# A change to a kernel

A Trainium2 kernel in raw Bass. Each change is traced through the code before it is run; then its result is given, and at the end why.

## The inputs

From the reference program:

~~~python
D_MODEL = 1024
BATCH = 1
SEQ = 512
DEPTH = 2
N_META = 16
D_MIX = D_MODEL
D_CONV = D_MIX // 2
CONV_WIDTH = 31
N_HEADS = 8
HEAD_DIM = 64
D_ATTN = N_HEADS * HEAD_DIM
N_IDX_HEADS = 8
IDX_DIM = 64
TOPK_MAX = 256
ROPE_THETA = 10000.0
Q_BLOCK = 64
POS_BLOCK = 128
LN_EPS = 1e-5
IDX_SCALE = IDX_DIM ** -0.5
IDX_W_SCALE = N_IDX_HEADS ** -0.5
DEEPNORM_ALPHA = (2.0 * DEPTH) ** 0.25
DEEPNORM_BETA = (8.0 * DEPTH) ** -0.25
IN_SIZES = [D_CONV, D_CONV, D_CONV, D_ATTN, D_ATTN, D_ATTN, D_ATTN,
            N_IDX_HEADS * IDX_DIM, IDX_DIM, N_IDX_HEADS]
D_IN = sum(IN_SIZES)
IN_SPLITS = [sum(IN_SIZES[:i + 1]) for i in range(len(IN_SIZES) - 1)]
DEPTH_2 = 1
GRID_W = 64
N_Q_HEADS = 8
N_KV_HEADS = 2
GQA_GROUP = N_Q_HEADS // N_KV_HEADS
ATTN_WIDTH = N_Q_HEADS * HEAD_DIM
KV_WIDTH = N_KV_HEADS * HEAD_DIM
Q_BLOCK_2 = 128
AXIAL_DIM = HEAD_DIM // 2
CHUNK = 128
N_GROUPS = 8
GMLP_WIDTH = 512
GROUP_DIM = GMLP_WIDTH // N_GROUPS
N_BRANCHES = 2
EPS = 1e-6
def setup_inputs(seed=0):
    out = dict(first_inputs(seed))
    for name, value in second_inputs(seed + 1).items():
        if name != "x":
            out[name + "_2"] = value
    return out
def setup_inputs(seed=0):
    import zlib
    import numpy as np
    out = dict(_drawn_inputs(seed))
    spreads = {}
    factors = {'conv_b': 8.0,
     'conv_ln_g': 8.0,
     'conv_ln_b': 8.0,
     'post_ln_g': 3.804,
     'post_ln_b': 3.414,
     'q_gain_2': 22.035,
     'k_gain_2': 8.0,
     'ln_v_gain_2': 23.06,
     'ln_v_bias_2': 57.509,
     'b_spatial_2': 22.08,
     'b_merge_2': 8.0}
    for name, (base, spread) in spreads.items():
        noise = np.random.default_rng([zlib.crc32(name.encode()), seed]).standard_normal(out[name].shape)
        drawn = base * np.exp(spread * noise) if base else spread * noise
        out[name] = __import__('jax').numpy.asarray(drawn.astype(out[name].dtype))
    for name, factor in factors.items():
        out[name] = (out[name] * factor).astype(out[name].dtype)
    return out
~~~

## The kernel

This version passes the check below. Parts that the changes do not touch are left out, as marked.

~~~python
from contextlib import ExitStack
import numpy as np
import concourse.bass as bass
from concourse import mybir
ALU = mybir.AluOpType
ACT = mybir.ActivationFunctionType
F32 = mybir.dt.float32
F32R = mybir.dt.float32r
BF16 = mybir.dt.bfloat16
P = 128
D = 1024
KD = D // P
SEQ = 512
META = 16
L = META + SEQ
PAD = 30
TAP_COUNT = PAD + 1
DC = 512
CT = DC // P
HEADS = 8
HD = 64
# ... lines 22 to 28 left out
IDX_W_SCALE = HEADS ** -0.5
# ... lines 30 to 33 left out
GD = DC // GROUPS
START = [0, 16, 144, 272, 400]
SIZE = [16, 128, 128, 128, 128]
END = [s + n for s, n in zip(START, SIZE)]
# ... lines 38 to 54 left out
def weight_stream():
# ... lines 56 to 90 left out
    for l in range(DEPTH):
        conv_input(l, 0)
        pairs(l, "qi")
        blocks.append(((l, "ki", 0), KD * (HD + HEADS), (l, "ki", 0)))
# ... lines 95 to 108 left out
    for c in range(0, 2 * KD, 2):
        blocks.append(((l, "gm", c), BLOCK, (l, "gm", c + 1)))
        uses.extend([(l, "gm", c), (l, "gm", c + 1)])
# ... lines 112 to 132 left out
def attention_items(l):
    return [(t, hd) for t in query_tiles(l) for hd in range(HEADS)]
# ... lines 135 to 170 left out
def attention_extras(l):
    tiles = list(query_tiles(l))
    n = len(attention_items(l))
    todo = {engine: [[] for _ in range(n)] for engine in ("pe", "act", "dve_middle", "dve", "pool")}
    for i, gate in enumerate(GATES_AHEAD):
        todo["dve"][i].append(gate)
    for i, gate in GATES_AT[l]:
        todo["pe"][i].append(gate)
        todo["act"][i].append(gate)
        todo["dve"][i + 1].append(gate)
    for i, first in enumerate(range(TAPS_AHEAD, len(TAPS), TAPS_PER_ITEM)):
        todo["dve"][i].append(("taps", first, first + TAPS_PER_ITEM))
    for t, i, forth, back in CONV_AT[l]:
        todo["pe"][i].append(("fwd", t, forth))
        todo["dve"][i + 1].append(("stats", t))
        todo["pool"][i + 1].append(("deviation", "conv", t))
        todo["dve"][i + 2].append(("norm", t))
        todo["pe"][i + 3].append(("back", t, back))
        todo["act"][i + 3].append(("affine", t))
        todo["dve"][i + 5].append(("y", "conv", t))
        todo["act"][i + 5].append(("hi", "conv", t))
        todo["pool"][i + 5].append(("lo", "conv", t))
    for j, t in enumerate(tiles[:-1]):
        i = (j + 1) * HEADS + 1
        todo["dve_middle"][i].append(("y", "attn", t))
        todo["act"][i].append(("hi", "attn", t))
        todo["pool"][i + 1].append(("lo", "attn", t))
    for i, key in SPLITS_AT[l]:
        for half in range(2):
            todo["act"][i + half].append(("split", NUMBER[(l, *key)], half))
        todo["pool"][i + 1].append(("weights", NUMBER[(l, *key)]))
    for i, part, t, buf in OUTPUT_AT[l]:
        todo["pe"][i].append(("wo", part, t, buf))
        todo["dve"][i + 1].append(("residual", part, t))
    for t, i in POST_AT[l]:
        todo["dve"][i].append(("aggregate", t))
        todo["pool"][i].append(("deviation", "post", t))
        todo["dve"][i + 1].append(("post", t))
        if l == DEPTH - 1:
            todo["act"][i + 1].append(("square", t))
            todo["pool"][i + 1].append(("input", t))
    todo["pe"][OUTPUT_CONV_AT[l]].append(("wo conv", 0))
    return todo
# ... lines 214 to 220 left out
        self.sem = sem
        self.counted = counted
        self.steps = {}
    def mark(self, step):
        assert step not in self.steps, step
        self.steps[step] = len(self.steps) + 1
        return self.sem
    def at(self, step):
        if self.counted is None:
            return 1
        return self.counted[step]
def build(nc, io, counted):
    with ExitStack() as ctx:
# ... lines 234 to 265 left out
        widx = sb("w_idx", [P, 4, HEADS])
# ... lines 267 to 302 left out
        SC_AT = where[0]
        score = sb("score", [P, SCORES])
        pt = [sb(f"probs_t{i}", [P, 640], at=SC_AT + 2560 * i) for i in range(2)]
# ... lines 306 to 318 left out
        v2 = sb("v2", [P, 4, 2 * HD])
        k2_hi = sb("k2_hi", [P, 2, SEQ], F32R)
        TABLES_AT = where[0]
# ... lines 322 to 334 left out
        pt2 = [sb(f"probs2_t{i}", [P, SEQ], at=TABLES_AT + 2048 * (1 + i)) for i in range(2)]
# ... lines 336 to 374 left out
        psum_full = signal("psum_full")
        act_took = signal("act_took")
# ... lines 377 to 402 left out
        def taken(use):
            if use[1] in ("O", "O2"):
                return y_made.sem, y_made.at((use[0], "attn", use[2]))
            by = dve_took if use[1] in TAKEN_BY_DVE else act_took
# ... lines 407 to 409 left out
        items2 = [(t, hd) for t in range(4) for hd in range(HEADS)]
        block = ctx.enter_context(nc.Block())
        @block.sync
        def _(sp):
            def load_weights(n):
                key, width, _ = BLOCKS[n]
                if n >= RING:
                    sp.wait_ge(psum_full.sem, psum_full.at(BLOCKS[n - RING][2]))
# ... lines 418 to 424 left out
            def load_post_ln(l):
                sp.wait_ge(psum_full.sem, psum_full.at((l, "fwd", 4)))
                sp.dma_start(ln_g[:, :], row(io["post_ln_g"][l], D)).then_inc(ln_loaded, 16)
                sp.dma_start(ln_b[:, :], row(io["post_ln_b"][l], D)).then_inc(ln_loaded, 16)
            def load_block2():
                sp.wait_ge(psum_full.sem, psum_full.at((DEPTH - 1, "fwd", 4)))
                for dst, src in (
# ... lines 432 to 434 left out
                ):
                    sp.dma_start(dst, src).then_inc(block2_loaded, 16)
                sp.dma_start(gain[:, :], row(io["norm_gain_2"][0], D)).then_inc(gain_loaded, 16)
            def load_mix():
                sp.wait_ge(normed.sem, normed.at((DEPTH - 1, "h", 4)))
                for dst, src in (
# ... lines 441 to 443 left out
                ):
                    sp.dma_start(dst, src).then_inc(mix_loaded, 16)
# ... lines 446 to 450 left out
            for dst, src in ((vec[:, :], io["vectors"]), (cos[:, :], io["rope_cos"]),
                             (sin[:, :], io["rope_sin"]), (ident[:, :], io["identity"])):
                sp.dma_start(dst, src).then_inc(consts_loaded, 16)
            for n in range(2, len(BLOCKS)):
                key = BLOCKS[n][0]
                if key == (0, "v", 0):
                    sp.dma_start(h[0:META, 0, :], io["meta_tokens"]).then_inc(h_loaded, 16)
# ... lines 458 to 471 left out
        def _(act):
# ... lines 473 to 486 left out
            def full(use):
                act.wait_ge(psum_full.sem, psum_full.at(use))
# ... lines 489 to 503 left out
            def take_channels(l, name, c):
                use = (l, name, c)
                first = META if l and name in ("q", "qi") else 0
                ps, _ = halves(use, first)
                if name == "a":
                    if l == 1:
                        act.wait_ge(tap_done.sem, tap_done.at((0, c, TAP_COUNT - 1)))
                    act.activation(pair(u[:, c, PAD:PAD + L]), ps, ACT.Copy, scale=0.5).then_inc(act_took.mark(use), 1)
                elif name == "g":
                    buf = shift_buffer(use)
                    act.activation(pair(buf[:, :]), ps, ACT.Tanh, scale=0.5).then_inc(act_took.mark(use), 1)
                else:
# ... lines 516 to 518 left out
                    if name == "q" and c == 0:
                        act.wait_ge(score_added.sem, score_added.at((l, HEADS - 1, 1)))
# ... lines 521 to 525 left out
                    got.then_inc(act_took.mark(use), 1)
                if (name, c) not in BESIDE_INDEX:
                    next_blocks(use)
            def take_index_keys(l):
# ... lines 530 to 532 left out
                if l == 1:
                    act.wait_ge(psum_full.sem, psum_full.at((0, "idx", HEADS - 1, 4)))
                act.activation(pair(ki[0:HD, :]), ps[0:HD], ACT.Copy)
                act.activation(pair(wit[HD:HD + HEADS, :]), ps[HD:HD + HEADS], ACT.Copy)
# ... lines 537 to 539 left out
                got.then_inc(act_took.mark(use), 1)
                next_blocks(use)
            def index_weights(l):
                use = (l, "wT", 0)
                ps = full(use)
                act.activation(widx[:, :, :], ps[:, 0, 0:4 * HEADS].rearrange("p (t x) -> p t x", t=4),
                               ACT.Copy, scale=IDX_W_SCALE).then_inc(act_took.mark(use), 1)
            def index_relu(l, first):
                for t, hd in [(t, first + odd) for t in INDEX_ORDER for odd in range(2)]:
# ... lines 549 to 553 left out
                    if END[t] <= 512:
                        src, dst = ps[:, 0, 0:END[t]], relu[n % 8][:, 0:END[t]]
                    else:
                        src, dst = ps[:, 0:2, 0:END[t] // 2], pair(relu[n % 8][:, 0:END[t]])
                    act.activation(dst, src, ACT.Relu, scale=IDX_SCALE).then_inc(act_took.mark(use), 1)
            def gate_tanh(l, name, c, half):
                use = (l, name, c, half)
                a, b = column_halves(META if l else 0)[half]
# ... lines 562 to 565 left out
            def take_v(l, t):
                use = (l, "v", t)
                ps = full(use)
                act.activation(v[0:SIZE[t], t, :], ps[0:SIZE[t], 0, :], ACT.Copy).then_inc(act_took.mark(use), 1)
# ... lines 570 to 577 left out
            def take_probs_t(l, i):
                t, hd = items[l][i]
                n = SIZE[t]
                use = (l, "PT", t, hd)
                act.wait_ge(psum_full.sem, psum_full.at(use))
                dst = pt[i % 2]
                if t == 0:
                    act.activation(dst[0:META, 0:n], bank["A"][0:META, 0, 0:n], ACT.Copy).then_inc(act_took.mark(use), 1)
                elif t < 4:
                    act.activation(dst[:, 0:t * P + n], bank["A"][:, 0, 0:t * P + n], ACT.Copy) \
                        .then_inc(act_took.mark(use), 1)
                else:
                    act.activation(dst[:, 0:t * P], bank["A"][:, 0, 0:t * P], ACT.Copy)
                    act.activation(dst[0:META, SEQ:SEQ + n], bank["B"][0:META, 1, 0:n], ACT.Copy) \
                        .then_inc(act_took.mark(use), 1)
# ... lines 593 to 598 left out
            def conv_affine(l, t):
# ... lines 600 to 608 left out
                got.then_inc(act_took.mark(use), 1)
                act.wait_ge(act_took.sem, act_took.at(use))
# ... lines 611 to 643 left out
            for l in range(DEPTH):
# ... lines 645 to 670 left out
                todo = extras[l]["act"]
                n = len(items[l])
                exps(l, 0)
                for i in range(n):
# ... lines 675 to 677 left out
                    for op in todo[i]:
# ... lines 679 to 706 left out
            def take_rows(name, t):
                use = (2, name, t)
                ps = full(use)
                if name == "q":
                    act.activation(qrow[t][:, 0:8, :], ps[:, 0, :].rearrange("p (h d) -> p h d", d=HD), ACT.Copy) \
                        .then_inc(act_took.mark(use), 1)
                elif name == "kv":
                    act.activation(qrow[t][:, 8:10, :], ps[:, 0, 0:P].rearrange("p (h d) -> p h d", d=HD), ACT.Copy)
                    act.activation(v2[:, t, :], ps[:, 0, P:2 * P], ACT.Copy).then_inc(act_took.mark(use), 1)
                elif name == "vin":
                    act.activation(vv[:, t, :], ps[:, 0, :], ACT.Gelu_apprx_tanh).then_inc(act_took.mark(use), 1)
                elif name == "u":
                    act.activation(ug[:, t, :], ps[:, 0, :], ACT.Gelu_apprx_tanh).then_inc(act_took.mark(use), 1)
                else:
                    act.activation(sgb[t][:, :], ps[:, 0, :], ACT.Silu).then_inc(act_took.mark(use), 1)
                next_blocks(use)
            def take_gates(name, c):
                use = (2, name, c)
                ps = full(use)
                if name == "ga":
                    act.activation(sga[:, c, :], ps[:, 0, :], ACT.Silu).then_inc(act_took.mark(use), 1)
                else:
                    if c == 0:
                        act.wait_ge(normed.sem, normed.at((2, "ug", 3)))
                    act.activation(tg[:, c, :], ps[:, 0, :], ACT.Tanh, scale=0.5, bias=bmerge[:, c:c + 1]) \
                        .then_inc(act_took.mark(use), 1)
            def take_qk_t(t):
# ... lines 734 to 737 left out
                for odd in range(2):
                    part = slice(HD * odd, HD * odd + HD)
                    act.activation(q2[t // 2][part, :, t % 2, odd, :],
                                   ps[part, 0, :].rearrange("p (c n) -> p c n", n=P), ACT.Copy)
                for g in range(2):
                    for s in range(2):
                        got = act.activation(k2_hi[HD * s:HD * s + HD, g, P * t:P * t + P],
                                             ps[HD * g:HD * g + HD, 1, 0:P], ACT.Copy)
                got.then_inc(hi_made.mark(use), 1)
            def exps2(i):
                t, hd = items2[i]
                use = (2, "S2", t, hd)
                act.wait_ge(rsum_made.sem, rsum_made.at((2, "max", i)))
                act.activation(e2[i % 3][:, :], psum(use)[:, 0, :], ACT.Exp, bias=nmax[:, i % 4:i % 4 + 1],
                               accum_out=psums[:, i % 4:i % 4 + 1]).then_inc(act_took.mark(use), 1)
            def take_probs2_t(i):
                t, hd = items2[i]
# ... lines 755 to 761 stand in the diff
                if part == "gm":
                    ps = full((2, "gmT", t))
                    act.activation(mlp_hi[:, :, c0:c1], ps[:, 0, :].rearrange("p (c n) -> p c n", n=P), ACT.Copy) \
                        .then_inc(hi_made.mark((2, "gm", t)), 1)
                else:
                    act.wait_ge(y_made.sem, y_made.at((2, "attn", t)))
                    act.activation(attn_hi[:, :, c0:c1], yt2[t % 2][:, :].rearrange("p (c n) -> p c n", n=P), ACT.Copy) \
                        .then_inc(hi_made.mark((2, "attn", t)), 1)
            def y2_hi(d):
                act.wait_ge(y_made.sem, y_made.at((2, "y", d)))
                act.activation(xhi[:, d, 0:SEQ], yt2[d % 2][:, :], ACT.Copy).then_inc(hi_made.mark((2, "y", d)), 1)
            for name in ("kv", "q"):
                for t in range(4):
                    take_rows(name, t)
            for name in ("vin", "u", "gb"):
                for t in range(4):
                    take_rows(name, t)
                    if name == "u":
                        take_qk_t(t)
            for c in range(CT):
                take_gates("ga", c)
                next_blocks((2, "ga", c))
            n, waiting = len(items2), []
            exps2(0)
            for i in range(n):
                if i + 1 < n:
                    exps2(i + 1)
                if i % 2 and i < 8:
                    part_hi("gm", i // 2)
                take_probs2_t(i)
                if i % 2 == 0:
                    take_gates("gm", i // 2)
                    waiting += [(m, half) for m in SPLIT_AT.get((2, "gm", i // 2), []) for half in range(2)]
                if i > 1 and i % HEADS == 1:
                    part_hi("attn", i // HEADS - 1)
                if waiting:
                    split_hi(*waiting.pop(0))
            assert not waiting
            part_hi("attn", 3)
            next_blocks((2, "yb", 0))
            for d in range(KD):
                if d == 4:
                    next_blocks((2, "ya", 3))
                    next_blocks((2, "yb", 4))
                y2_hi(d)
            next_blocks((2, "ya", 7))
            next_blocks((2, "wo", 0, 0))
            for t in range(4):
                act.wait_ge(dve_took.sem, dve_took.at((2, "wo", 1, t)))
                act.activation(tg[:, 2 * t:2 * t + 2, :], h[:, t + 1, :].rearrange("p (a b) -> p a b", a=2), ACT.Square,
                               accum_out=psums[:, t:t + 1]).then_inc(exp_made.mark(("out", t)), 1)
        @block.gpsimd
        def _(pool):
# ... lines 815 to 822 left out
            def reciprocal_deviation(step, src, n, rows, slot, scale, eps):
                pool.tensor_scalar(veps[0:rows, slot:slot + n], src, scale, eps, ALU.mult, ALU.add) \
# ... lines 825 to 843 left out
            pool.memset(mask[0:META, MASK0_AT:MASK0_AT + META], 0.0).then_inc(set_up.mark("mask"), 1)
            pool.wait_ge(set_up.sem, set_up.at("mask"))
            pool.affine_select(out=mask[0:META, MASK0_AT:MASK0_AT + META],
                               in_=mask[0:META, MASK0_AT:MASK0_AT + META], compare_op=ALU.is_ge, fill=HIDE,
                               base=0, pattern=[[-1, META]], channel_multiplier=1) \
# ... lines 849 to 852 left out
            for l in range(DEPTH):
                for use in USES[USES.index((l, "a", 0)):USES.index((l, "q", 0))]:
                    next_blocks(use)
                for t in INDEX_ORDER:
                    a = SCORE_AT[t] + START[t]
                    pool.wait_ge(score_added.sem, score_added.at((l, HEADS - 1, t)))
# ... lines 859 to 889 left out
            def unit_scale(name, t):
                h0, h1 = (0, HEADS) if name == "q" else (HEADS, HEADS + 2)
# ... lines 892 to 912 left out
            for c in range(2 * KD):
                next_blocks((2, "gm", c))
# ... lines 915 to 922 left out
        def _(pe):
# ... lines 924 to 944 left out
            def channel_weights(l, name, c):
                if name == "ki":
                    n, width, cols, at = NUMBER[(l, "ki", 0)], HD + HEADS, HD + HEADS, 0
# ... lines 948 to 951 left out
            def product(ps, w, cols, at, pieces):
                for kt in range(KD):
                    for wp, xp in PASSES:
                        for i, a, b in pieces:
                            mm = pe.matmul(ps[0:cols, i, 0:b - a], w[wp][:, kt, at:at + cols], x[xp][:, kt, a:b],
                                           start=(kt == 0 and wp + xp == 0), stop=(kt == KD - 1 and wp == 1))
                return mm
            def pieces_of(l, name):
                (a, m), (_, b) = column_halves(META if l and name in ("zc", "za", "q", "qi") else 0)
                return (0, a, m), (1, m, b)
            def channels(l, name, c, buf=None):
                use = (l, name, c)
                w, cols, at = channel_weights(l, name, c)
                pieces = ((0, META, L),) if l == 2 else pieces_of(l, name)
                ps = claim(use, buf or next_buf("AB"))
                product(ps, w, cols, at, pieces).then_inc(psum_full.mark(use), 1)
            def gate_half(l, name, c, half, buf):
# ... lines 969 to 972 left out
                product(ps, w, cols, at, ((0, a, b),)).then_inc(psum_full.mark(use), 1)
            def rows(use, first_block, act_parts, c0, n_blocks, width=DC, at=0, kts=4, waits=None, banks=None):
                ps = claim(use, *(banks or (next_buf("AB"),)))
                for half in range(n_blocks):
                    w = [part[:, :].rearrange("p (k c) -> p k c", k=kts) for part in weights(first_block + half)]
                    for kk in range(kts):
# ... lines 979 to 981 left out
                        for wp, xp in PASSES:
                            mm = pe.matmul(ps[:, 0, 0:width], act_parts[xp][:, kt, c0:c0 + P], w[wp][:, kk, at:at + width],
                                           start=(kt == 0 and wp + xp == 0), stop=(kt == KD - 1 and wp == 1))
                mm.then_inc(psum_full.mark(use), 1)
            def index_weights(l):
                use = (l, "wT", 0)
                ps = claim(use, next_buf("CD"))
                pe.wait_ge(act_took.sem, act_took.at((l, "ki", 0)))
                for t in MAIN:
                    mm = pe.transpose(ps[:, 0, (t - 1) * HEADS:t * HEADS], wit[HD:HD + HEADS, START[t]:END[t]],
                                      ident[HD:HD + HEADS, HD:HD + HEADS])
                mm.then_inc(psum_full.mark(use), 1)
            def logits(uses, banks, qs, ks_of, hd, t):
# ... lines 995 to 999 left out
                for i, (a, b) in enumerate(pieces):
                    for odd in range(2):
                        s = HD * odd
                        mm = pe.matmul(banks[odd][0:SIZE[t], i, 0:b - a], qs[s:s + HD, hd // 2, START[t]:END[t]],
                                       ks_of[s:s + HD, a:b], start=True, stop=True)
                        if i == len(pieces) - 1:
                            mm.then_inc(psum_full.mark(uses[odd]), 1)
            def index_scores(l, hd):
                pe.wait_ge(rope_made.sem, rope_made.at((l, "ki", "copy")))
                pe.wait_ge(rope_made.sem, rope_made.at((l, "qi", hd // 2)))
                for t in INDEX_ORDER:
                    uses = [(l, "idx", hd + odd, t) for odd in range(2)]
                    if t == 4:
                        banks = [claim(use, "CD"[odd]) for odd, use in enumerate(uses)]
                    else:
                        buf = {3: index_buf[0], 2: "C", 1: "D"}[t]
                        banks = [claim(use, buf, (odd,)) for odd, use in enumerate(uses)]
                    logits(uses, banks, qi, ki, hd, t)
            def attention_logits(l, i):
                t, hd = items[l][i]
                uses = [(l, "S", t, hd + odd) for odd in range(2)]
                banks = [claim(use, "CD"[odd], (0,) if t < 4 else (0, 1)) for odd, use in enumerate(uses)]
                logits(uses, banks, q, k[:, hd // 2, :], hd, t)
            def turn_probs(l, i):
                t, hd = items[l][i]
                n = SIZE[t]
                use = (l, "PT", t, hd)
                main = claim(use, "A", (0,))
                if t == 4:
                    claim(use, "B", (1,))
                pe.wait_ge(probs_made.sem, probs_made.at((l, i)))
                src = e[i % 4]
                for j in range(1, t + 1):
                    pe.transpose(main[:, 0, (j - 1) * P:(j - 1) * P + n], src[0:n, START[j]:END[j]], ident[0:n, 0:n])
                if t < 4:
                    meta = main[0:META, 0, t * P:t * P + n]
                else:
                    meta = bank["B"][0:META, 1, 0:n]
                pe.transpose(meta, src[0:n, 0:META], ident[0:n, 0:n]).then_inc(psum_full.mark(use), 1)
            def probs_times_v(l, i):
                t, hd = items[l][i]
# ... lines 1041 to 1056 stand in the diff
                ps = claim(use, buf, (1,))
                n = SIZE[t]
                for c in range(CT):
                    pe.wait_ge(tap_done.sem, tap_done.at((l, c, TAP_COUNT - 1)))
                    mm = pe.transpose(ps[0:n, 0, c * P:c * P + P], acc[:, c, START[t]:END[t]], ident[:, :])
                mm.then_inc(psum_full.mark(use), 1)
            def turn_conv_back(l, t, buf):
                use = (l, "back", t)
                ps = claim(use, buf, (1,))
                n = SIZE[t]
                pe.wait_ge(dve_took.sem, dve_took.at((l, "fwd", t)))
                for c in range(CT):
                    mm = pe.transpose(ps[:, 0, c * P:c * P + n], cnorm[t][0:n, c * P:c * P + P], ident[0:n, 0:n])
                mm.then_inc(psum_full.mark(use), 1)
            def turn_rows(l, t):
                use = (l, "xT", t)
# ... lines 1073 to 1075 left out
                src = h[0:n, t, :] if l == 0 else hn[t % 2][0:n, :]
                for kt in range(KD):
                    mm = pe.transpose(ps[:, kt // 4, kt % 4 * P:kt % 4 * P + n], src[:, kt * P:kt * P + P], ident[0:n, 0:n])
                mm.then_inc(psum_full.mark(use), 1)
            def output_half(l, n, half, t, ps):
# ... lines 1081 to 1084 left out
                for kk in range(4):
                    kt = half * 4 + kk
                    for wp, xp in PASSES:
                        mm = pe.matmul(ps, x[xp][:, kt, START[t]:START[t] + P], w[wp][:, kk, 0:DC],
                                       start=(kt == 0 and wp + xp == 0), stop=(kt == KD - 1 and wp == 1))
                return mm
            def output_rows(l, n, t, buf, bank_=1):
                use = (l, "wo", n, t)
                ps = claim(use, buf, (bank_,))[:, 0, :]
                mm = output_half(l, n, 0, t, ps)
                if (n, t) == (1, 3):
                    mm.then_inc(psum_full.mark((l, "wo", 1, 3, "conv")), 1)
                output_half(l, n, 1, t, ps).then_inc(psum_full.mark(use), 1)
            def output_conv(l, n):
                ps = claim((l, "wo", n, 4), OUTPUT_BANK[n], (1,))[:, 0, :]
                output_half(l, n, 0, 4, ps).then_inc(psum_full.mark((l, "wo", n, 4, "conv")), 1)
            def output_attn(l, n):
                output_half(l, n, 1, 4, bank[OUTPUT_BANK[n]][:, 1, :]).then_inc(psum_full.mark((l, "wo", n, 4)), 1)
            def x_ready(l, t):
                pe.wait_ge(dve_took.sem, dve_took.at((l, "xT", t)))
            for l in range(DEPTH):
                if l == 0:
# ... lines 1107 to 1110 left out
                    def term(c, kt, wp, xp):
                        for i, a, b in pieces:
                            mm = pe.matmul(banks[c][0:cols, i, 0:b - a], w[wp][:, kt, P * c:P * c + cols], x[xp][:, kt, a:b],
                                           start=(kt == 0 and wp + xp == 0), stop=(kt == KD - 1 and wp == 1))
                        return mm
# ... lines 1116 to 1122 left out
                    for c in (0, 1):
                        for kt in range(KD):
# ... lines 1125 to 1129 left out
                            mm = term(c, kt, 1, 0)
                        mm.then_inc(psum_full.mark(uses[c]), 1)
                    channels(0, "g", 0)
                else:
# ... lines 1134 to 1148 left out
                    for use, ps, w, cols, at, second in (started[0], started[2], started[1]):
                        product(ps, w, cols, at, (second,)).then_inc(psum_full.mark(use), 1)
# ... lines 1151 to 1153 left out
                channels(l, "ki", 0)
                beside, index_buf[0] = next_buf("AB"), "AB"[(turn["AB"] + 1) % 2]
                for i, (name, c) in enumerate(BESIDE_INDEX):
                    channels(l, name, c, buf=beside)
                    if i == 0:
                        index_weights(l)
                    index_scores(l, 2 * i)
                for name in ("q", "k"):
                    for c in range(CT):
                        channels(l, name, c)
                for t in TILES:
                    rows((l, "v", t), NUMBER[(l, "v", 0)], x, START[t], 2)
                todo = extras[l]["pe"]
                n = len(items[l])
                for gate, buf in zip(GATES_AHEAD, GATE_BANKS_AHEAD):
                    gate_half(l, *gate, buf)
# ... lines 1170 to 1179 stand in the diff
                        elif op[0] == "fwd":
                            turn_conv(l, *op[1:])
                        elif op[0] == "back":
                            turn_conv_back(l, *op[1:])
                        elif op[0] == "wo":
# ... lines 1185 to 1194 stand in the diff
                    turn_rows(l, 1)
                output_rows(l, 1, 3, "A", 0)
                if l < DEPTH - 1:
                    turn_rows(l, 0)
                    turn_rows(l, 1)
                output_attn(l, 0)
                turn_rows(l, 2)
                output_attn(l, 1)
            SPARE = "B", (1,)
            def merge_gate(c):
                use = (2, "gm", c)
                w, cols, at = channel_weights(2, "gm", c)
                ps = claim(use, *SPARE)
                product(ps, w, cols, at, ((0, META, L),)).then_inc(psum_full.mark(use), 1)
            def turn_qk(t):
                use = (2, "qkT", t)
                ps = claim(use, next_buf("CD"))
                pe.wait_ge(normed.sem, normed.at((2, "rope", t)))
                src = qrot[t][:, :, :].rearrange("p h d -> p (h d)")
                for c in range(5):
                    mm = pe.transpose(ps[:, c // 4, c % 4 * P:c % 4 * P + P], src[:, c * P:c * P + P], ident[:, :])
                mm.then_inc(psum_full.mark(use), 1)
            def mix_positions(pair_):
# ... lines 1218 to 1222 left out
                for i in range(2):
                    g = 2 * pair_ + i
                    mm = pe.matmul(ps[:, i, 0:4 * GD], wst[:, g, :], vv[:, :, g * GD:g * GD + GD], start=True, stop=True)
                mm.then_inc(psum_full.mark(use), 1)
            def turn_mlp(t):
# ... lines 1228 to 1231 left out
                for c in range(CT):
                    mm = pe.transpose(ps[:, 0, c * P:c * P + P], ug[:, t, c * P:c * P + P], ident[:, :])
                mm.then_inc(psum_full.mark(use), 1)
            def logits2(i):
                t, hd = items2[i]
                use = (2, "S2", t, hd)
                ps = claim(use, "CD"[i // 2 % 2], (i % 2,))
                rows_ = q2[t // 2][:, hd // 2, t % 2, hd % 2, :]
                pe.matmul(ps[:, 0, :], rows_, k2_hi[:, hd // 4, :], start=True, stop=False)
                pe.matmul(ps[:, 0, :], rows_, k2_lo[:, hd // 4, :], start=False, stop=True) \
                    .then_inc(psum_full.mark(use), 1)
            def turn_probs2(i):
                t, hd = items2[i]
                use = (2, "PT2", t, hd)
                ps = claim(use, "A", (i % 2,))
                pe.wait_ge(probs_made.sem, probs_made.at((2, i)))
                for j in range(4):
                    mm = pe.transpose(ps[:, 0, j * P:j * P + P], e2[i % 3][:, j * P:j * P + P], ident[:, :])
                mm.then_inc(psum_full.mark(use), 1)
# ... lines 1251 to 1262 stand in the diff
                w = [part[:, :].rearrange("p (k c) -> p k c", k=CT) for part in weights(n)]
                parts = (attn_hi, attn_lo) if name == "ya" else (mlp_hi, mlp_lo)
                ps = claim(use, buf or next_buf("AB"))
                for kt in range(CT):
                    for wp, xp in PASSES:
                        mm = pe.matmul(ps[:, 0, :], w[wp][:, kt, d % 4 * P:d % 4 * P + P], parts[xp][:, kt, :],
                                       start=(kt == 0 and wp + xp == 0), stop=(kt == CT - 1 and wp == 1))
                mm.then_inc(psum_full.mark(use), 1)
            for t in range(4):
                x_ready(1, t + 1)
                rows((2, "kv", t), NUMBER[(2, "kv", 0)], x, META + P * t, 1, 2 * P, 0, KD)
                if t < 2:
                    turn_rows(1, t + 3)
            for t in range(4):
                rows((2, "q", t), NUMBER[(2, "q", 0)], x, META + P * t, 2)
            for name in ("vin", "u", "gb"):
                for t in range(4):
                    rows((2, name, t), NUMBER[(2, name, 0)], x, META + P * t, 2)
                    if name == "u":
                        turn_qk(t)
            turn["CD"] = 1
            for c in range(CT):
# ... lines 1285 to 1303 stand in the diff
                branch("yb", d, None if d else "C")
                if d == 0:
                    for t in range(4):
                        pe.wait_ge(lo_made.sem, lo_made.at((2, "attn", t)))
                branch("ya", d)
            for half in range(2):
                for t in range(4):
                    def merged(kt):
                        pe.wait_ge(lo_made.sem, lo_made.at((2, "y", kt)))
                    rows((2, "wo", half, t), NUMBER[(2, "wo", half, 0)], x, P * t, 2,
                         waits=merged if half + t == 0 else None)
        @block.vector
        def _(dve):
            def full(use):
                dve.wait_ge(psum_full.sem, psum_full.at(use))
                return psum(use)
            def pair(ap):
                return ap.rearrange("p (a b) -> p a b", a=2)
            def gate_conv_input(l, c):
                buf = xs[SHIFT_AT[(l, "g", c)] % 4]
                dve.wait_ge(act_took.sem, act_took.at((l, "g", c)))
                dve.scalar_tensor_tensor(u[:, c, PAD:PAD + L], buf[:, :], 1.0, u[:, c, PAD:PAD + L],
                                         ALU.add, ALU.mult).then_inc(u_made.mark((l, c)), 1)
            def conv(l, first, last):
                x0 = META if l else 0
                for c, tap in TAPS[first:last]:
                    at = V_CONVW + (l * TAP_COUNT + tap) * CT + c
                    w = vec[:, at:at + 1]
                    src = u[:, c, tap + x0:tap + L]
                    dst = acc[:, c, x0:L]
                    if tap == 0:
                        dve.wait_ge(u_made.sem, u_made.at((l, c)))
                        b = vec[:, V_CONVB + l * CT + c:V_CONVB + l * CT + c + 1]
                        got = dve.tensor_scalar(dst, src, w, b, ALU.mult, ALU.add)
                    else:
                        dve.wait_ge(tap_done.sem, tap_done.at((l, c, tap - 1)))
                        got = dve.scalar_tensor_tensor(dst, src, w, dst, ALU.mult, ALU.add)
                    got.then_inc(tap_done.mark((l, c, tap)), 1)
            def rope(l, name, c):
                use = (l, name, c)
                first = META if l and name in ("q", "qi") else 0
# ... lines 1345 to 1347 left out
                dve.wait_ge(act_took.sem, act_took.at(use))
# ... lines 1349 to 1357 left out
            def add_scores(l, first):
                if first == 0:
                    dve.wait_ge(act_took.sem, act_took.at((l, "wT", 0)))
                for t, hd in [(t, first + odd) for t in INDEX_ORDER for odd in range(2)]:
                    dve.wait_ge(act_took.sem, act_took.at((l, "idx", hd, t)))
                    dst = score[:, SCORE_AT[t]:SCORE_AT[t] + END[t]]
                    src = relu[(hd * 4 + t - 1) % 8][:, 0:END[t]]
                    w = widx[:, t - 1, hd:hd + 1]
                    if hd == 0:
                        got = dve.tensor_scalar(dst, src, w, 0.0, ALU.mult, ALU.add)
                    else:
                        dve.wait_ge(score_added.sem, score_added.at((l, hd - 1, t)))
                        got = dve.scalar_tensor_tensor(dst, src, w, dst, ALU.mult, ALU.add)
# ... lines 1371 to 1384 left out
                        dve.wait_ge(topk_max.sem, topk_max.at((l, "cut")))
# ... lines 1386 to 1409 left out
            def masked_logits(l, i):
# ... lines 1411 to 1416 left out
                if i >= 4:
                    dve.wait_ge(psum_full.sem, psum_full.at((l, "PT", *items[l][i - 4])))
# ... lines 1419 to 1421 left out
                if END[t] <= 512:
                    src = ps[0:n, 0, 0:END[t]]
                else:
                    src, m, dst = ps[0:n, 0:2, 0:END[t] // 2], pair(m), pair(dst)
                dve.tensor_tensor_reduce(dst, src, m, -SCALE, 3.0e38, ALU.add, ALU.min,
# ... lines 1427 to 1436 left out
            def gate(l, name, c, half):
                use = (l, name, c, half)
                a, b = column_halves(META if l else 0)[half]
# ... lines 1440 to 1443 left out
            def y_part(l, part, t):
# ... lines 1445 to 1450 left out
                if part == "attn":
                    use = (l, "O", t)
                    ps = full(use)
                    _, middle = column_halves(META if l else 0)[0]
# ... lines 1455 to 1458 left out
                else:
# ... lines 1460 to 1464 left out
                    _, middle = column_halves(META if l else 0)[0]
# ... lines 1466 to 1496 left out
            def second_input(t):
                l = DEPTH - 1
                dve.wait_ge(normed.sem, normed.at((l, "h", t)))
                if t > 2:
                    dve.wait_ge(psum_full.sem, psum_full.at((l, "xT", t - 2)))
# ... lines 1502 to 1505 left out
            def x_lo(l, t):
# ... lines 1507 to 1509 left out
                src = psum(use)[:, :, :].rearrange("p a (k n) -> p (a k) n", n=P)[:, :, 0:n]
                dve.tensor_tensor(xlo[:, :, START[t]:END[t]], src, xhi[:, :, START[t]:END[t]].bitcast(F32),
# ... lines 1512 to 1528 left out
            for l in range(DEPTH):
# ... lines 1530 to 1543 left out
                todo = [("q", c) for c in range(CT)] + [("k", c) for c in range(CT)]
                def between(r):
                    if r > 1 and (r - 2) % 3 < 2 and todo:
                        rope(l, *todo.pop(0))
                topk(l, between)
                for name, c in todo:
                    rope(l, name, c)
                middle, todo = extras[l]["dve_middle"], extras[l]["dve"]
# ... lines 1552 to 1554 left out
                for i in range(n):
# ... lines 1556 to 1560 left out
                    for op in todo[i]:
# ... lines 1562 to 1620 left out
            def qk_squares(t, name):
                h0, h1 = (0, HEADS) if name == "q" else (HEADS, HEADS + 2)
                row, step = qrow[t][:, h0:h1, :], (2, name + "sq", t)
                dve.wait_ge(act_took.sem, act_took.at((2, "q" if name == "q" else "kv", t)))
# ... lines 1625 to 1652 left out
            def v_rows(t):
                step = (2, "v", t)
                row = vv[:, t, :]
                dve.wait_ge(act_took.sem, act_took.at((2, "vin", t)))
# ... lines 1657 to 1667 left out
            def qk_lo(t):
# ... lines 1669 to 1671 left out
                for odd in range(2):
                    part, other = slice(HD * odd, HD * odd + HD), slice(HD - HD * odd, P - HD * odd)
                    tile = q2[t // 2][:, :, t % 2, odd, :]
# ... lines 1675 to 1682 left out
            def u_rows(t):
                dve.wait_ge(act_took.sem, act_took.at((2, "gb", t)))
                dve.wait_ge(act_took.sem, act_took.at((2, "u", t)))
# ... lines 1686 to 1696 left out
            def mlp_low(t):
                use = (2, "gmT", t)
                dve.wait_ge(hi_made.sem, hi_made.at((2, "gm", t)))
                c0, c1 = P * t, P * t + P
                dve.tensor_tensor(mlp_lo[:, :, c0:c1], psum(use)[:, 0, :].rearrange("p (c n) -> p c n", n=P),
                                  mlp_hi[:, :, c0:c1].bitcast(F32), ALU.subtract).then_inc(dve_took.mark(use), 1)
            def max2(i):
                t, hd = items2[i]
                ps = full((2, "S2", t, hd))
                if i >= 4:
                    dve.wait_ge(act_took.sem, act_took.at((2, "S2", *items2[i - 4])))
                dve.tensor_reduce(nmax[:, i % 4:i % 4 + 1], ps[:, 0, :], mybir.AxisListType.X, ALU.max, negate=True) \
                    .then_inc(rsum_made.mark((2, "max", i)), 1)
            def normalise2(i):
                t, hd = items2[i]
                dve.wait_ge(act_took.sem, act_took.at((2, "S2", t, hd)))
# ... lines 1713 to 1716 left out
            def attn2_part(t):
                use = (2, "O2", t)
                dve.wait_ge(psum_full.sem, psum_full.at((2, "PV2", t, HEADS - 1)))
# ... lines 1720 to 1754 left out
            for t in range(4):
                qk_rows(t)
            for t in range(4):
                v_rows(t)
            for t in range(4):
                qk_lo(t)
            for t in range(4):
                u_rows(t)
            for pair_ in range(4):
                mlp_gate(pair_)
            n = len(items2)
            max2(0)
            max2(1)
            for i in range(n):
                normalise2(i)
                if i > 1 and i % HEADS == 1:
                    attn2_part(i // HEADS - 1)
                if i + 2 < n:
                    max2(i + 2)
                if i % 2 and i < 8:
                    mlp_low(i // 2)
                if i > 2 and i % HEADS == 2:
                    attn2_lo(i // HEADS - 1)
            attn2_part(3)
            attn2_lo(3)
            for d in range(KD):
                merge(d)
                if d:
                    merge_lo(d - 1)
            merge_lo(KD - 1)
            for t in range(4):
                last_residual(0, t)
            for t in range(4):
                last_residual(1, t)
                if t:
                    last_norm(t - 1)
            last_norm(3)
        out = {name: s.steps for name, s in signals.items()}
        out["psum"] = psum_of
# ... lines 1794 to 1817 left out
def pack_weights(i):
    sizes = [512, 512, 512, 512, 512, 512, 512, 512, 64, 8]
    names = ["a", "g", "zc", "q", "k", "v", "za", "qi", "ki", "wi"]
    at = dict(zip(names, np.cumsum([0] + sizes)))
    names2 = ["q", "kv", "ga", "u", "vin", "gb", "gm"]
    at2 = dict(zip(names2, np.cumsum([0, 512, 256, 512, 512, 512, 512])))
    out = np.empty((len(BLOCKS), P, BLOCK), np.asarray(i["w_in"]).dtype)
    for n, (key, _, _) in enumerate(BLOCKS):
        l, name, x = key[0], key[1], key[2]
        if l < DEPTH:
# ... lines 1828 to 1832 left out
            elif name == "ki":
                out[n] = column_block(w, at["ki"], HD + HEADS)
# ... lines 1835 to 1883 left out
~~~

## The check

Each version is built for the chip and then run in the instruction-level simulator with its race detector on. The run must end, and the outputs must be finite and agree with the reference within bounds. A version can fail by a data race, a semaphore race, a deadlock, NaN or inf, wrong values, a read of memory that it has not written, or a refusal by the build. The simulator fills memory that was never written with NaN and refuses most reads of bytes that still belong to an earlier tile.

## Change 1, to the kernel above

~~~diff
--- before.py
+++ after.py
@@ -755,7 +755,7 @@
                 use = (2, "PT2", t, hd)
                 ps = full(use)
                 if i >= 2:
-                    act.wait_ge(psum_full.sem, psum_full.at((2, "PV2", *items2[i - 2])))
+                    act.wait_ge(psum_full.sem, psum_full.at((2, "PV2", *items2[i - i % 2 - 1])))
                 act.activation(pt2[i % 2][:, :], ps[:, 0, :], ACT.Copy).then_inc(act_took.mark(use), 1)
             def part_hi(part, t):
                 c0, c1 = P * t, P * t + P
@@ -1041,16 +1041,18 @@
                 n = SIZE[t]
                 use = (l, "O", t)
                 ps = claim(use, "B", (0,)) if hd == 0 else bank["B"]
-                pe.wait_ge(act_took.sem, act_took.at((l, "PT", t, hd)))
-                s = HD * (hd % 2)
-                out = ps[s:s + HD, 0, hd // 2 * P:hd // 2 * P + n]
-                src = pt[i % 2]
-                mm = pe.matmul(out, v[0:META, 0, hd * HD:hd * HD + HD], src[0:META, t * P:t * P + n],
-                               start=True, stop=(t == 0))
-                for j in range(1, t + 1):
-                    mm = pe.matmul(out, v[:, j, hd * HD:hd * HD + HD], src[:, (j - 1) * P:(j - 1) * P + n],
-                                   start=False, stop=(j == t))
-                if hd == HEADS - 1:
+                pe.wait_ge(act_took.sem, act_took.at((l, "PT", t, hd + 1)))
+                for j in [0] + list(range(1, t + 1)):
+                    for odd in range(2):
+                        s, col = HD * odd, (hd + odd) * HD
+                        src = pt[odd]
+                        if j == 0:
+                            keys, probs = v[0:META, 0, col:col + HD], src[0:META, t * P:t * P + n]
+                        else:
+                            keys, probs = v[:, j, col:col + HD], src[:, (j - 1) * P:(j - 1) * P + n]
+                        mm = pe.matmul(ps[s:s + HD, 0, hd // 2 * P:hd // 2 * P + n], keys, probs,
+                                       start=(j == 0), stop=(j == t))
+                if hd == HEADS - 2:
                     mm.then_inc(psum_full.mark(use), 1)
             def turn_conv(l, t, buf):
                 use = (l, "fwd", t)
@@ -1170,10 +1172,7 @@
                 for c in range(CT):
                     pe.wait_ge(rope_made.sem, rope_made.at((l, "q", c)))
                     pe.wait_ge(rope_made.sem, rope_made.at((l, "k", c)))
-                attention_logits(l, 0)
-                for i in range(n):
-                    if i % 2 == 0 and i + 2 < n:
-                        attention_logits(l, i + 2)
+                def woven(i):
                     for op in todo[i]:
                         if op[0] in ("za", "zc"):
                             gate_half(l, *op, "AB"[op[1] % 2])
@@ -1185,10 +1184,17 @@
                             output_rows(l, *op[1:])
                         else:
                             output_conv(l, *op[1:])
+                attention_logits(l, 0)
+                for i in range(0, n, 2):
+                    if todo[i] and i + 2 < n:
+                        attention_logits(l, i + 2)
                     turn_probs(l, i)
-                    if i:
-                        probs_times_v(l, i - 1)
-                probs_times_v(l, n - 1)
+                    if not todo[i] and i + 2 < n:
+                        attention_logits(l, i + 2)
+                    woven(i)
+                    turn_probs(l, i + 1)
+                    woven(i + 1)
+                    probs_times_v(l, i)
                 turn["AB"] = 1
                 output_conv(l, 1)
                 if l == DEPTH - 1:
@@ -1251,12 +1257,14 @@
             def probs_times_v2(i):
                 t, hd = items2[i]
                 ps = claim((2, "O2", t), "B", (0,)) if hd == 0 else bank["B"]
-                pe.wait_ge(act_took.sem, act_took.at((2, "PT2", t, hd)))
-                s, g = HD * (hd % 2), hd // 4
+                pe.wait_ge(act_took.sem, act_took.at((2, "PT2", t, hd + 1)))
+                g = hd // 4
                 for j in range(4):
-                    mm = pe.matmul(ps[s:s + HD, 0, hd // 2 * P:hd // 2 * P + P], v2[:, j, g * HD:g * HD + HD],
-                                   pt2[i % 2][:, j * P:j * P + P], start=(j == 0), stop=(j == 3))
-                mm.then_inc(psum_full.mark((2, "PV2", t, hd)), 1)
+                    for odd in range(2):
+                        s = HD * odd
+                        mm = pe.matmul(ps[s:s + HD, 0, hd // 2 * P:hd // 2 * P + P], v2[:, j, g * HD:g * HD + HD],
+                                       pt2[odd][:, j * P:j * P + P], start=(j == 0), stop=(j == 3))
+                mm.then_inc(psum_full.mark((2, "PV2", t, hd + 1)), 1)
             def branch(name, d, buf=None):
                 use = (2, name, d)
                 n = NUMBER[(2, name, d - d % 4)]
@@ -1285,19 +1293,18 @@
                 channels(2, "ga", c)
                 mix_positions(c)
             n = len(items2)
-            for i in range(3):
+            for i in range(4):
                 logits2(i)
-            for i in range(n):
-                if i + 3 < n:
+            for i in range(0, n, 2):
+                turn_probs2(i)
+                turn_probs2(i + 1)
+                if 2 <= i and i + 2 < n:
+                    logits2(i + 2)
                     logits2(i + 3)
-                if i % 2 == 0:
-                    merge_gate(i // 2)
-                if i % 2 and i < 8:
+                merge_gate(i // 2)
+                probs_times_v2(i)
+                if i < 8:
                     turn_mlp(i // 2)
-                turn_probs2(i)
-                if i:
-                    probs_times_v2(i - 1)
-            probs_times_v2(n - 1)
             for t in range(4):
                 pe.wait_ge(dve_took.sem, dve_took.at((2, "gmT", t)))
             for d in range(KD):
~~~

### Trace

1. Hunks in diff order.
   - `take_probs2_t` (ACT): its `psum_full` wait moves from item `i - 2` to item `i - i % 2 - 1`, guarding `pt2[i % 2]`.
   - `probs_times_v` (PE): handles items i and i+1 together into bank B half 0, reads `pt[0]` and `pt[1]`, waits for PT of `hd + 1`, and marks O at `hd == HEADS - 2`.
   - First attention loop (PE): `woven(i)` holds the extras. The order per pair is turn(i), extras(i), turn(i+1), extras(i+1), PV(i), with logits i+2 before or after turn(i).
   - `probs_times_v2` (PE): does a pair, waits for PT2 of `hd + 1`, and marks PV2 for `hd + 1` only.
   - Second attention loop (PE): four logits ahead, then per pair turn(i), turn(i+1), logits i+2 and i+3, merge gate, PV2, turn_mlp.

2. Do the PV2 keys still exist? The marks are now for items 1, 3, ..., 31. The ACT wait for i=2 and i=3 names item 1, for i=4 and i=5 item 3, and for i=31 item 29. All are odd. `attn2_part` waits on `HEADS - 1` = 7, which is odd and marked at hd=6. The printed readers of PV2 match. Item 2's copy into `pt2[0]` waits for item 1's mark, which sits on the last matmul of pair 0. MATMULs complete in program order, so both slots have been read by then.

3. First-loop `pt` slots: `take_probs_t` has no wait on PV, only on PT of its own item. Pair 0 on PE is turn(0), turn(1), PV(0,1). Turn(2) follows PV(0,1) in the queue, so `psum_full` at PT(2) implies that the reads of `pt[0]` and `pt[1]` have finished. Item 3 follows likewise, and so do the later pairs, ending with items 30 and 31 when there are 32. PV(0) waits for `act_took` at PT item 1, which is marked after item 0 on ACT, so both slots are written. No overlap is left open.

4. Are the interleaved accumulation groups in bank B half 0 legal? The even head writes partitions 0-63 and the odd head 64-127, at the same columns. The Trainium skill's PSUM page says that `first_mm` clears bits per bank and 32-partition quadrant, and that groups in different quadrants are independent. Within one half, a later head's start clears bits of columns whose sums are already finished, and only data is read afterwards. With t=4, n=128 and j=0..4 the order is start, three middle, stop for each half. The same holds for `probs_times_v2` with j=0..3. The two column halves contract over the same rows, so this is not a pair of different row tiles.

5. O mark in the first loop: `hd == HEADS - 2` is 6, the pair 6 and 7, and the final `mm` is the odd head's last. The next tile's claim of B half 0 waits for `y_made` of the earlier tile, whose DVE step waits for O. In DVE order that is `dve_middle` at item 9. PE reaches PV(8) only after turn(9), and O of the earlier tile was marked before turn(8), so this chain advances.

6. Can the first loop's moved extras block? ACT work at item i that waits for a gate from `woven(i)` now sees turn(i) issued before it. Turn(i) needs only `probs_made` and the release of bank A by item i-1. Turn(i+1) needs ACT's copy of item i, and `woven(i)` comes before it. On odd items `woven(i+1)` comes before PV(i), so a gate wait on ACT ahead of its copy of i+1 is also served. The exact ACT and DVE order around lines 675 to 706 and 1552 to 1620 is left out; no printed line shows a cycle here.

7. Second loop, logits: items 0 to 3 take C0, C1, D0, D1. At i=2, logits 4 and 5 reclaim C0 and C1 after the exps of items 0 and 1. At i=28, logits 30 and 31 are issued, and at i=30 none. All 32 are issued once.

8. Second loop, first pair on PE with the waits: turn_probs2(0) waits for `probs_made` (2,0) and turn_probs2(1) for (2,1). Then comes `merge_gate(0)`, then `probs_times_v2(0)`, which waits with `pe.wait_ge(act_took.sem, act_took.at((2, "PT2", t, hd + 1)))`, that is PT2 of item 1. Only after that comes `turn_mlp(0)`.

9. ACT on the same stretch. i=0: exps2(1), take_probs2_t(0), `take_gates("gm", 0)`. i=1: exps2(2), then `if i % 2 and i < 8: part_hi("gm", i // 2)`, that is `part_hi("gm", 0)`, and only then `take_probs2_t(1)`. In `part_hi` the gm branch begins with `ps = full((2, "gmT", t))`, and `full` is `act.wait_ge(psum_full.sem, psum_full.at(use))`.

10. Can ACT get past `part_hi("gm", 0)`? The gmT mark for tile 0 is made on PE by `turn_mlp(0)`, the function whose final line is `mm.then_inc(psum_full.mark(use), 1)`. In the new PE order it stands behind `probs_times_v2(0)`. That call waits for the `act_took` count of PT2 item 1, which is made only by the copy in `take_probs2_t(1)`, behind `part_hi("gm", 0)` on ACT. PE waits for ACT's item 1 copy, ACT waits for PE's `turn_mlp(0)`, and each is in program order on its own queue.

11. Could another increment satisfy either wait? `psum_full` is marked on PE, which is stopped, and the gmT value is numbered after PV2 of item 1. `act_took` is marked by ACT, and ACT is stopped before the increment that gives PT2 of item 1 its number. DVE cannot help: `mlp_low(0)` itself waits for `hi_made` of gm 0. Before the change, `if i % 2 and i < 8: turn_mlp(i // 2)` ran at i=1 ahead of turn_probs2(1), and the only PV2 work ahead of it was none, so ACT's `part_hi` was served first.

12. Does the prior merge gate break the cycle? `take_gates("gm", 0)` on ACT at i=0 is served by `merge_gate(0)`, which is ahead of PV2(0). Both engines therefore arrive at the cycle and stop there; timing cannot change it.

13. Weighing: the slot reuse, the PSUM groups and the key names close on the printed lines. The circular wait in steps 8 to 11 is met on every schedule at the first pair of the second attention. The forecast is a deadlock between `probs_times_v2(0)` on PE and `part_hi("gm", 0)` on ACT.

Verdict before the run: it deadlocks (chance of passing: 2 in 100).

### Result

The version deadlocked.

~~~text
DeadlockException: Deadlock detected!
simulate(): machine quiescent with 46 timeline(s) still parked — deadlock:
  core 0 I-11910: parked on SemWait { wait: SyncWait { sync_type: semaphore, id: 124, ant_name: Some("hi_made"), wait_mode: sem_ge_imm, wait_value: Some(39), wait_reg: None }, receive_overhead_ns: 7 }
  core 0 I-1594: parked on SemWait { wait: SyncWait { sync_type: semaphore, id: 121, ant_name: Some("psum_full"), wait_mode: sem_ge_imm, wait_value: Some(395), wait_reg: None }, receive_overhead_ns: 8 }
  core 0 I-2228: parked on SemWait { wait: SyncWait { sync_type: semaphore, id: 115, ant_name: Some("weights_minus"), wait_mode: sem_ge_imm, wait_value: Some(55), wait_reg: None }, receive_overhead_ns: 8 }
  core 0 I-316: parked on SemWait { wait: SyncWait { sync_type: semaphore, id: 121, ant_name: Some("psum_full"), wait_mode: sem_ge_imm, wait_value: Some(400), wait_reg: None }, receive_overhead_ns: 0 }
[cut]
~~~

## Trying a fix

Steps 8 to 11 found it: `psum_full` 395 is gmT 0, awaited by `part_hi("gm", 0)`; `hi_made` 39 is likely `mlp_low(0)`. `turn_mlp` must precede PV2. Behind it, `turn_probs2(3)` needs `normalise2(3)`, behind `max2(4)`, whose logits come later; they must precede `turn_probs2(i + 1)`.

~~~diff
--- before.py
+++ after.py
@@ -1298,12 +1298,12 @@
             for i in range(0, n, 2):
                 turn_probs2(i)
-                turn_probs2(i + 1)
                 if 2 <= i and i + 2 < n:
                     logits2(i + 2)
                     logits2(i + 3)
                 merge_gate(i // 2)
-                probs_times_v2(i)
                 if i < 8:
                     turn_mlp(i // 2)
+                turn_probs2(i + 1)
+                probs_times_v2(i)
             for t in range(4):
                 pe.wait_ge(dve_took.sem, dve_took.at((2, "gmT", t)))
~~~

PE now issues `turn_mlp(0)` before it needs ACT's item 1 copy, and logits 4 and 5 before `turn_probs2(3)`, so both cycles open. `merge_gate` and `turn_mlp` need only the ACT step of item i, which `turn_probs2(i)` serves. Each pair still ends in one interleaved PV2. The remaining risk is a left-out wait in `claim`, `normalise2` or the weight splits, or a race on a reused slot; the printed order speaks against both. Chance of passing: 87 in 100.

The patched version passed the check.

The pass confirms the patched order, not each move alone; it was not run on a chip. It cures the fault, keeping pairs and interleaved PV2 but giving up the adjacent transposes. "`psum_full` 395 is gmT 0" rests partly on marks in left-out lines, and `mlp_low(0)` was guessed. The printed part of the message shows no wait on `act_took`, so PE's side of the cycle is read from the code. "need only the ACT step of item i" is false: `merge_gate` also waits for its weights and the release of `SPARE`.

## Why change 1 failed

The code gives the rule: each engine meets its waits in program order, so what serves a wait may not queue behind a step needing that waiter's later work. Before the change, `turn_mlp(0)` preceded `turn_probs2(1)`, and `logits2(i + 3)` preceded `turn_probs2(i)`, so DVE's `max2` was served. The Trainium skill's page on debugging hangs names unsatisfiable semaphore waits, so a chip would hang too.

The trace in hindsight. The forecast was right. Step 6 is false in one detail: at t=4, `turn_probs` also claims half 1 of bank B, so turn(i) does not need only `probs_made` and the release of bank A. Step 7 counts the logits correctly but did not check them against `max2` on DVE, and so missed the second cycle, which the code shows and the failing run stopped short of. Steps 8 to 10 decided it. Step 10 took the use marked by `turn_mlp` from its name, since those lines are left out. Step 11 rightly excluded other increments and placed `mlp_low(0)` as a waiter. Step 6 also rested on left-out ACT and DVE lines in the first loop; that loop is the same in the patched version, which passed.

To carry over. When a PE loop is regrouped into pairs, so that a product waits for the second item's copy, check every PE step placed behind that product for a wait, on any engine, that stands before that copy or before a step that the copy needs. Check also every PE step placed behind the second item's transpose for a DVE wait that stands before that item's probabilities.
